# A change to a kernel

A Trainium2 kernel in raw Bass. Each change is traced through the code before it is run; then its result is given, and at the end why.

## The inputs

From the reference program:

~~~python
D_MODEL = 1024
BATCH = 1
SEQ = 512
DEPTH = 1
DEC_BATCH = 8
DEC_SEQ = 1
PAST_LEN = 1024
PAGE_SIZE = 128
MIX_WIDTH = D_MODEL
MLA_WIDTH = D_MODEL // 2
POOL_WIDTH = MIX_WIDTH - MLA_WIDTH
MLA_HEADS = 4
V_HEAD = MLA_WIDTH // MLA_HEADS
QK_NOPE = 128
QK_ROPE = 64
Q_LORA = 384
KV_LORA = 256
MLA_SCALE = (QK_NOPE + QK_ROPE) ** -0.5
Q_BLOCK = 128
POOL_WINDOWS = (2, 4, 8, 16)
POOL_GROUPS = len(POOL_WINDOWS)
POOL_GROUP_W = POOL_WIDTH // POOL_GROUPS
POOL_STATE = max(POOL_WINDOWS) - 1
N_MEM = 256
MEM_HEADS = 4
MEM_HEAD_DIM = D_MODEL // MEM_HEADS
MEM_SCALE = MEM_HEAD_DIM ** -0.5
D_FF = -(-8 * D_MODEL // (3 * 256)) * 256
IN_WIDTH = Q_LORA + KV_LORA + QK_ROPE + POOL_WIDTH
ROPE_THETA = 10000.0
EPS = 1e-6
kernel_name = "hymba_mla_pool_memxattn_step"
~~~

The reference program's inputs, by name, type and shape:

~~~text
x_prompt: float32 [1, 512, 1024]
x_sample: float32 [8, 1, 1024]
mem_prompt: float32 [1, 256, 1024]
cache_kv_latent: float32 [1, 80, 128, 256]
cache_k_rope: float32 [1, 80, 128, 64]
cache_pool: float32 [1, 8, 15, 512]
cache_mem_k: float32 [1, 8, 256, 4, 256]
cache_mem_v: float32 [1, 8, 256, 4, 256]
page_table: int32 [8, 8]
norm_mix: float32 [1, 1024]
w_in: float32 [1, 1024, 1216]
q_norm: float32 [1, 384]
w_uq: float32 [1, 384, 768]
kv_norm: float32 [1, 256]
w_uk: float32 [1, 256, 4, 128]
w_uv: float32 [1, 256, 4, 128]
w_pool: float32 [1, 4, 128, 128]
pool_scale: float32 [1, 512]
w_out: float32 [1, 1024, 1024]
norm_x: float32 [1, 1024]
mem_norm: float32 [1, 1024]
w_xq: float32 [1, 1024, 1024]
w_mk: float32 [1, 1024, 1024]
w_mv: float32 [1, 1024, 1024]
w_xo: float32 [1, 1024, 1024]
norm_ffn: float32 [1, 1024]
w_gate: float32 [1, 1024, 2816]
w_up: float32 [1, 1024, 2816]
w_down: float32 [1, 2816, 1024]
norm_final: float32 [1024]
~~~

## The kernel

This version passes the check below. Parts that the changes do not touch are left out, as marked.

~~~python
from contextlib import ExitStack
import numpy as np
import concourse.bass as bass
from concourse import mybir
F32 = mybir.dt.float32
F32R = mybir.dt.float32r
I32 = mybir.dt.int32
U32 = mybir.dt.uint32
ALU = mybir.AluOpType
ACT = mybir.ActivationFunctionType
AX = mybir.AxisListType.X
P = 128
D = 1024
KD = D // P
TP = 512
NB = 8
T = TP + NB
# ... lines 18 to 20 left out
NH = 4
QL, KVL, RP, PW = 384, 256, 64, 512
NOPE = 128
QH = NOPE + RP
KQ = QL // P
PAGE, NPG = 128, 8
NPHYS = 80
TPP = PAGE * NPG // P
# ... lines 29 to 33 left out
NST = 15
EPS = 1e-6
MLA_SCALE = float(QH) ** -0.5
MEM_SCALE = float(MD) ** -0.5
# ... lines 38 to 46 stand in the diff
S_UV = S_POOL + 1
S_OUT = S_UV + 1
S_MK = S_OUT + KD
S_MV = S_MK + KD
# ... lines 51 to 58 left out
        self.at = {k: n for n, k in enumerate(keys)}
# ... lines 60 to 64 left out
def bank_order():
# ... lines 66 to 84 left out
    us = units()
    for n, (h, i) in enumerate(us):
        o += [("pt", h, i)]
        if i == 0 and h:
            o += [("uv", h - 1)]
        if n + 2 < len(us):
            o += [("s",) + us[n + 2]]
        if i == 1 and h + 1 < NH:
            o += [("ql", h + 1, 0), ("ql", h + 1, 1)]
# ... lines 94 to 101 stand in the diff
            o += [("mt", k) for k in range(4)]
    for j in range(16):
        o += [("mm", j)]
        if j >= 2 and j % 2 == 0:
# ... lines 106 to 127 left out
def val_order():
# ... lines 129 to 148 left out
    o += [("qx", p, f) for p in (0, 1) for f in (0, 1)]
    o += [("pm", g) for g in range(4)]
    o += [("qr", p, f) for p in (0, 1) for f in (0, 1)]
    o += [("qls",), ("sprod",)]
    us = units()
# ... lines 154 to 160 stand in the diff
            o += [("ms", "mem"), ("memn",)]
    o += [("ms", "nx", f) for f in (0, 1)]
    for m in range(KD):
        o += [("xq", m, f) for f in (0, 1)]
# ... lines 165 to 176 left out
def split_order():
# ... lines 178 to 193 left out
    o += [("ql", 0, 0), ("ql", 0, 1)]
    for h, i in units():
        o += [("pt", h, i)]
        if i == 0 and h:
            o += [("uv", h - 1)]
        if i == 1 and h + 1 < NH:
# ... lines 200 to 206 stand in the diff
            o += [("mt", k) for k in range(4)]
    for j in range(16):
        if j < 8:
            o += [("mm", j)]
# ... lines 211 to 220 left out
ROOTS = ["n1", "nq", "nkv", "mem", "nx", "nf", "nz"]
def in_value(m, f):
    if m < 3:
        return ("cq", m, f)
# ... lines 225 to 231 stand in the diff
    "in": in_value, "un": lambda h, f: ("qn", h, f), "ur": lambda p, f: ("qx", p, f), "qls": lambda: ("qls",),
    "o": lambda m, f: ("xo1", m, f), "xq": lambda m, f: ("xq", m, f), "xo": lambda m, f: ("xo2", m, f),
    "g": lambda j, f: ("gv", j, f), "d": lambda m, f: ("xo3", m, f),
}
def build(nc, a, consts, outs):
    (y_p, y_s, o_kvp, o_krp, o_poolp, o_mk, o_mv, o_kvs, o_krs, o_pools) = outs
    BANK, VAL, SPLIT = Order(bank_order()), Order(val_order()), Order(split_order())
    ctx = ExitStack()
    with ctx:
        base = -(-nc.sbuf_base // 64) * 64
        RB = T * 4
        where = {"at": base}
        def take(n):
            at = where["at"]
            where["at"] = at + -(-n // 32) * 32
            assert where["at"] <= nc.sbuf_usable_end, where["at"]
            return at
        def at(name, shape, dt, offset):
            return nc.alloc_sbuf_tensor_at(name, [P] + shape, dt, offset=offset)
        def keep(name, shape, dt=F32):
            return at(name, shape, dt, take(4 * int(np.prod(shape))))
        xT = keep("xT", [KD, T])
        wraw = keep("wraw", [RAW, 1024])
        whi = keep("whi", [SPL, 1024], F32R)
        wlo = keep("wlo", [SPL, 1024], F32R)
# ... lines 257 to 265 stand in the diff
        rstd_q = keep("rstd_q", [T])
        acc = keep("acc", [T])
        sq = keep("sq", [TH])
        tmp = keep("tmp", [4, TH])
        qls = keep("qls", [2, NH, NB])
        stat = keep("stat", [4, 2])
        cstat = keep("cstat", [4, 2, 4])
# ... lines 273 to 283 stand in the diff
        a0 = take(16 * RB)
        A_hi = at("A_hi", [KD, T], F32R, a0)
        A_lo = at("A_lo", [KD, T], F32R, a0 + KD * RB)
        g0 = where["at"]
        g1 = nc.sbuf_usable_end
        where["at"] = g0
        rope_c = keep("rope_c", [T])
        rope_s = keep("rope_s", [T])
        cT = keep("cT", [2, T])
        kr = keep("kr", [T])
        o_keys = where["at"]
# ... lines 295 to 298 left out
        o_cn = where["at"]
        cn_hi = keep("cn_hi", [4, KVL], F32R)
        cn_lo = keep("cn_lo", [4, KVL], F32R)
        o_wuk = where["at"]
# ... lines 303 to 305 left out
        o_cq = take(6 * RB)
# ... lines 307 to 310 left out
        o_ring = take(20480)
# ... lines 312 to 316 left out
        o_ol = take(4 * RB)
# ... lines 318 to 320 left out
        qx = at("qx", [2, T], F32, o_ol)
        rstd_kv = at("rstd_kv", [T], F32, o_ol + 2 * RB)
        krx = at("krx", [T], F32, o_ol + 3 * RB)
        o_b1, o_b2, o_b3 = b0, b0 + 4 * RB, b0 + 12 * RB
# ... lines 325 to 334 left out
        c_nat = at("c_nat", [4, KVL], F32, o_b3)
        kr_nat = at("kr_nat", [4, RP], F32, o_b3 + 4096)
        smp_nat = at("smp_nat", [KVL + RP], F32, o_b3 + 5120)
# ... lines 338 to 355 stand in the diff
        mT_hi = at("mT_hi", [KD, NMEM], F32R, g0)
        mT_lo = at("mT_lo", [KD, NMEM], F32R, g0 + KD * NMEM * 4)
        m_nat = at("m_nat", [2, D], F32, g0 + 2 * KD * NMEM * 4)
# ... lines 359 to 381 left out
        sig = keep("sig", [2, TH])
        upv = keep("upv", [2, TH])
        hv = keep("hv", [2, TH])
# ... lines 385 to 391 stand in the diff
        bank_free = [sem(f"bank_free{i}") for i in range(RING)]
        w_loaded = [sem(f"w_loaded{i}") for i in range(RAW)]
        w_hi, w_lo = sem("w_hi"), sem("w_lo")
        down_used = sem("down_used")
        val = sem("val")
        hi, lo = sem("hi"), sem("lo")
        root = sem("root")
        sums = sem("sums")
        dve_step, act_step, gp_step = sem("dve_step"), sem("act_step"), sem("gp_step")
        consts_in, gains_in, x_in, wuk_in, cp_in, rope_in, ids_in, mem_in = (
            sem(n) for n in ("consts_in", "gains_in", "x_in", "wuk_in", "cp_in", "rope_in", "ids_in", "mem_in"))
        ones_set, pads_set = sem("ones_set"), sem("pads_set")
        winsum = sem("winsum")
# ... lines 405 to 411 stand in the diff
        mem_sq = sem("mem_sq")
        s_exp, c_exp = sem("s_exp"), sem("c_exp")
        sig_set = sem("sig_set")
        qcs_set = sem("qcs_set")
        stored = sem("stored")
        kv_st = sem("kv_st")
        y_st = [sem(f"y_st{i}") for i in range(2)]
        def gain(row):
            return gT[:, row:row + 1]
        def full(eng, key):
            n = BANK[key]
            eng.wait_ge(bank_full[n % RING], n // RING + 1)
            return ps[:, n % RING]
# ... lines 425 to 430 left out
        def freed(eng, key):
            if key[0] in BY_LOW:
                eng.wait_ge(lo, SPLIT[key] + 1)
            elif key[0] in BY_VALUE:
                eng.wait_ge(val, VAL[BY_VALUE[key[0]](*key[1:])] + 1)
            else:
                eng.wait_ge(bank_free[BANK[key] % RING], free_count[key])
        def frees(ins, key):
            assert key in free_count
            ins.then_inc(bank_free[BANK[key] % RING], 1)
# ... lines 441 to 503 left out
        def _(sp):
            def load_w(s):
# ... lines 506 to 509 left out
                for c0, width, src in parts:
                    sp.dma_start(view[:, :, c0:c0 + width], src).then_inc(w_loaded[s % RAW], 16)
# ... lines 512 to 515 left out
            row = 0
            for name, n in (("norm_mix", 8), ("norm_x", 8), ("norm_ffn", 8), ("norm_final", 8), ("mem_norm", 8),
                            ("pool_scale", 4), ("q_norm", 3), ("kv_norm", 2)):
                g = a[name] if name == "norm_final" else a[name][0]
                sp.dma_start(gains[row:row + n, :], g.rearrange("(c p) -> c p", p=P)).then_inc(gains_in, 16)
# ... lines 521 to 530 left out
            sp.dma_start(small[:, :], consts[:, c + 2 * T:]).then_inc(rope_in, 16)
            for i in range(NPG):
                rows = slice(i * P // NPG, (i + 1) * P // NPG)
# ... lines 534 to 538 left out
            sp.wait_ge(lo, SPLIT["uvs",] + 1)
# ... lines 540 to 544 left out
            for n in range(2 * NB):
# ... lines 546 to 549 left out
                src = a["cache_mem_k" if n < NB else "cache_mem_v"][0, n % NB]
                sp.dma_start(kv_ring[:, n % K3, :, :], src.rearrange("(p m) h d -> p m (h d)", m=2)).then_inc(kv_in[n % K3], 16)
# ... lines 552 to 558 left out
        def _(gp):
            steps, done = [0], [0]
            def step(ins):
                steps[0] += 1
                ins.then_inc(gp_step, 1)
                gp.wait_ge(gp_step, steps[0])
            gp.memset(ones[:, :], 1.0).then_inc(ones_set, 1)
            gp.wait_ge(ones_set, 1)
            def squares(norm, src, chunks, at_):
                prev = {"n1": None, "nq": "n1", "nkv": "nq", "nx": "nkv", "nf": "nx", "nz": "nf"}[norm]
                for c in range(chunks):
                    for f in (0, 1):
                        if norm == "n1":
                            gp.wait_ge(val, VAL["x1", c] + 1 if f == 0 else VAL["xs1",] + 1)
                        else:
                            gp.wait_ge(val, VAL[src, c, f] + 1)
# ... lines 575 to 580 left out
                        else:
                            step(gp.tensor_tensor(sq[:, :], x, x, ALU.mult))
                            ins = gp.tensor_tensor(acc[:, c0:c1], acc[:, c0:c1], sq[:, :], ALU.add)
                            if c == chunks - 1:
                                ins.then_inc(sums, 1)
                                done[0] += 1
                                gp.wait_ge(sums, done[0])
# ... lines 588 to 591 left out
            gp.memset(up[:, :, 0:NST], 0.0).then_inc(pads_set, 1)
            gp.wait_ge(pads_set, 1)
            squares("nq", "cq", 3, lambda c: cq[:, c, :])
            squares("nkv", "ckv", 2, lambda c: cT[:, c, :])
            gp.wait_ge(ids_in, 16 * NPG)
            gp.wait_ge(rope_in, 16 * 3)
            gp.tensor_scalar(row_ids[:, :], page_ids[:, :], float(PAGE // TPP), row_in_page[:, 0:1],
                             ALU.mult, ALU.add).then_inc(rows_known, 1)
            gp.wait_ge(rows_known, 1)
            full(gp, ("in", 9, 1))
            for i, t in enumerate((qr_hi, qr_lo)):
                for h in range(NH):
                    r0 = RP * (1 - h % 2)
                    gp.memset(t[r0:r0 + RP, h, :].bitcast(F32), 0.0).then_inc(pads_set, 1)
                    gp.wait_ge(pads_set, NH * i + h + 2)
            for g in range(4):
                gp.wait_ge(val, VAL["up", g, 1] + 1)
                if g:
                    gp.wait_ge(val, VAL["pm", g - 1] + 1)
                src = up[:, g, :]
                n = NST + T
                for lvl in range(g + 1):
                    d = 1 << lvl
                    dst = (ws1, ws2)[(g - lvl) % 2]
                    ins = gp.tensor_tensor(dst[:, 2 * d - 1:n], src[:, 2 * d - 1:n], src[:, d - 1:n - d], ALU.add)
                    if lvl == g:
                        ins.then_inc(winsum, 1)
                        gp.wait_ge(winsum, g + 1)
# ... lines 620 to 625 stand in the diff
                if b == 0:
# ... lines 627 to 649 stand in the diff
        @block.scalar
        def _(act):
            splits = [0]
# ... lines 653 to 660 left out
            def high(key, dst, src, scale=1.0):
                assert SPLIT[key] == splits[0], key
                splits[0] += 1
                act.activation(dst, src, ACT.Copy, scale=scale).then_inc(hi, 1)
            def after(key):
                act.wait_ge(val, VAL[key] + 1)
            def stage(key, dst, src):
                frees(act.activation(dst, src, ACT.Copy), key)
# ... lines 669 to 737 left out
            act.dma_start(o_kvs[0].rearrange("b t r -> (b t) r"), smp_nat[0:NB, 0:KVL]).then_inc(stored, 16)
            act.dma_start(o_krs[0].rearrange("b t r -> (b t) r"), smp_nat[0:NB, KVL:KVL + RP]).then_inc(stored, 16)
# ... lines 740 to 746 left out
            us = units()
            def exps(n):
# ... lines 749 to 751 left out
                frees(act.activation(prob[:, n % 2, 0:(i + 1) * P], b[:, 0:(i + 1) * P], ACT.Exp,
                                     bias=stat[:, 1, n % 2:n % 2 + 1], scale=MLA_SCALE,
                                     accum_out=stat[:, 2, n % 2:n % 2 + 1]), ("s", h, i))
            exps(0)
            for n, (h, i) in enumerate(us):
# ... lines 757 to 761 left out
                if i == 0 and h:
                    high(("uv", h - 1), A_hi[:, h - 1, 0:TP], full(act, ("uv", h - 1)))
                if i == 1 and h + 1 < NH:
                    for r in (0, 1):
                        high(("ql", h + 1, r), ql_hi[:, r, :], full(act, ("ql", h + 1, r)))
                if i == 3:
# ... lines 768 to 783 stand in the diff
                if m == 1:
                    act.wait_ge(mem_in, 32)
                    for t in (0, 1):
                        act.activation(m_sq[:, t, :], m_nat[:, t, :], ACT.Square, accum_out=mem_ss[:, t:t + 1]).then_inc(mem_sq, 1)
                for f, (c0, c1) in enumerate(HALF):
                    after(("xo1", m, f))
# ... lines 790 to 796 left out
            def rows(n):
# ... lines 798 to 805 left out
                if j == 3:
                    freed(act, ("mn", n))
                    dst = (o_mk, o_mv)[n // 4][0, 0].rearrange("(t p) h d -> p t (h d)", p=P)
                    act.dma_start(dst, kv_nat[:, :, :]).then_inc(kv_st, 16)
# ... lines 810 to 827 left out
            def cexps(h):
                after(("cnegm", h))
                for ip in (0, 1):
                    b = full(act, ("cs", h, ip))
                    for i in (0, 1):
                        c = 2 * ip + i
                        ins = act.activation(Pc[:, h % 2, ip, i, :], b[:, i * NMEM:(i + 1) * NMEM], ACT.Exp,
                                             bias=cstat[:, 1, h % 2, c:c + 1], scale=MEM_SCALE,
                                             accum_out=cstat[:, 2, h % 2, c:c + 1])
# ... lines 837 to 847 left out
            act.activation(Pcs[:, :, :, :], Dc[:, :, :, :], ACT.Exp, scale=MEM_SCALE).then_inc(c_exp, 1)
# ... lines 849 to 869 left out
            for t in range(5):
# ... lines 871 to 877 left out
                dst = y_p[0, t * P:(t + 1) * P, :] if t < 4 else y_s.rearrange("b t d -> (b t) d")
                act.dma_start(dst, y_nat[0:n, t % 2, :]).then_inc(y_st[t % 2], 16)
            assert splits[0] == len(SPLIT.at)
        @block.vector
        def _(dve):
            steps, splits, vals = [0], [0], [0]
            def step(ins):
                steps[0] += 1
                ins.then_inc(dve_step, 1)
                dve.wait_ge(dve_step, steps[0])
            def value(key, ins):
                assert VAL[key] == vals[0], key
                vals[0] += 1
                ins.then_inc(val, 1)
            def own(key):
                dve.wait_ge(val, VAL[key] + 1)
            def settle():
                dve.wait_ge(val, vals[0])
                if splits[0]:
                    dve.wait_ge(lo, splits[0])
# ... lines 898 to 901 left out
            def low(key, dst, src, high, g=None):
                assert SPLIT[key] == splits[0], key
                splits[0] += 1
                dve.wait_ge(hi, SPLIT[key] + 1)
                rest(dst, src, high, g).then_inc(lo, 1)
# ... lines 907 to 918 left out
            def add_residual(key, out_key, m, f):
                c0, c1 = HALF[f]
                b = full(dve, key)
                settle()
                ins = dve.tensor_tensor(xT[:, m, c0:c1], b[:, 0:TH], xT[:, m, c0:c1], ALU.add)
                value(out_key, ins)
            def scaled(key, dst, r, f, out_key):
                c0, c1 = HALF[f]
                b = full(dve, key)
# ... lines 928 to 934 stand in the diff
            b = full(dve, ("xs",))
            ins = dve.tensor_copy(xT[:, :, TP:T], b[:, 0:KD * NB].rearrange("p (c n) -> p c n", c=KD))
            value(("xs1",), ins)
            for c in range(KD):
                ins = dve.tensor_copy(xT[:, c, 0:TP], full(dve, ("xt", c)))
                value(("x1", c), ins)
# ... lines 941 to 961 left out
            for m in range(10):
# ... lines 963 to 965 left out
                for f, (c0, c1) in enumerate(HALF):
                    if m < 3:
                        dst, key = cq[:, m, c0:c1], ("cq", m, f)
                    elif m < 5:
                        dst, key = cT[:, m - 3, c0:c1], ("ckv", m - 3, f)
                    elif m == 5:
                        dst, key = krx[:, c0:c1], ("krx", f)
                    else:
                        dst, key = up[:, m - 6, NST + c0:NST + c1], ("up", m - 6, f)
# ... lines 975 to 1022 left out
            for g in range(4):
                for f, (c0, c1) in enumerate(HALF):
                    low(("py", g, f), A_lo[:, 4 + g, c0:c1], full(dve, ("py", g, f))[:, 0:TH], A_hi[:, 4 + g, c0:c1],
                        gain(G_PS + g))
                if g < 2:
                    for f in (0, 1):
# ... lines 1029 to 1036 stand in the diff
                        low(("qr", g, f), qr_lo[RP:P, 2 * g + 1, c0:c1], qx[RP:P, g, c0:c1], qr_hi[RP:P, 2 * g + 1, c0:c1])
            for t in range(4):
                low(("cn", t), cn_lo[:, t, :], c_nat[:, t, :], cn_hi[:, t, :])
            ins = dve.tensor_copy(qls[:, :, :, :], full(dve, ("qls",))[:, 0:2 * NH * NB].rearrange("p (r h b) -> p r h b", r=2, h=NH))
            value(("qls",), ins)
            own(("qls",))
            def over_heads(x):
# ... lines 1044 to 1053 stand in the diff
            us = units()
            def maxes(n):
                h, i = us[n]
                b = full(dve, ("s", h, i))
                settle()
                step(dve.tensor_tensor(b[:, i * P:(i + 1) * P], b[:, i * P:(i + 1) * P], mask[:, :], ALU.add))
                step(dve.reduce_max(stat[:, 0, n % 2:n % 2 + 1], b[:, 0:(i + 1) * P], AX))
                value(("negm", h, i), dve.tensor_scalar(stat[:, 1, n % 2:n % 2 + 1], stat[:, 0, n % 2:n % 2 + 1],
                                                        -MLA_SCALE, None, ALU.mult))
            maxes(0)
            dve.wait_ge(stored, 16 * 7)
            for n, (h, i) in enumerate(us):
                if n + 1 < len(us):
                    maxes(n + 1)
                freed(dve, ("s", h, i))
                step(dve.reciprocal(stat[:, 3, n % 2:n % 2 + 1], stat[:, 2, n % 2:n % 2 + 1]))
                value(("pn", h, i), dve.tensor_scalar(prob[:, n % 2, 0:(i + 1) * P], prob[:, n % 2, 0:(i + 1) * P],
                                                      stat[:, 3, n % 2:n % 2 + 1], None, ALU.mult))
# ... lines 1072 to 1075 left out
                if i == 0 and h:
                    low(("uv", h - 1), A_lo[:, h - 1, 0:TP], full(dve, ("uv", h - 1)), A_hi[:, h - 1, 0:TP])
                if i == 1 and h + 1 < NH:
                    for r in (0, 1):
                        low(("ql", h + 1, r), ql_lo[:, r, :], full(dve, ("ql", h + 1, r)), ql_hi[:, r, :])
                if i == 3:
# ... lines 1082 to 1094 stand in the diff
                ins = dve.reduce_max(cols[0:NB * NH, 2].rearrange("p b h -> p (b h)")[:, 0:1], b[0:NB * NH, 0:P], AX)
                frees(ins, mxt)
                freed(dve, mxt)
                value(diag_key, dve.tensor_scalar(diag[0:NB * NH, :], ident[0:NB * NH, 0:NB * NH],
                                                  cols[0:NB * NH, 2].rearrange("p b h -> p (b h)")[:, 0:1], None, ALU.mult))
                b = full(dve, mxb)
                frees(dve.tensor_copy(cols[:, 3].rearrange("p b h -> p (b h)"), b[:, 0:NB * NH]), mxb)
# ... lines 1102 to 1136 stand in the diff
                    add_residual(("o", m, f), ("xo1", m, f), m, f)
                for f, (c0, c1) in enumerate(HALF):
                    low(("xo1", m, f), B_lo[:, m, c0:c1], xT[:, m, c0:c1], B_hi[:, m, c0:c1], gain(G_X + m))
                if m == 1:
                    dve.wait_ge(mem_sq, 2)
                    value(("ms", "mem"), dve.tensor_scalar(mem_ss[:, 2:4], mem_ss[:, 0:2], 1.0 / D, EPS, ALU.mult, ALU.add))
# ... lines 1143 to 1146 left out
                    for k in range(4):
                        b = full(dve, ("mt", k))
                        dve.wait_ge(hi, SPLIT["mt", k] + 1)
# ... lines 1150 to 1152 left out
            def rows(n):
# ... lines 1154 to 1253 left out
        def _(pe):
            uses, order = [0], bank_order()
            def out(key):
                n = BANK[key]
                assert n == uses[0], key
                uses[0] += 1
                if n >= RING:
                    freed(pe, order[n - RING])
                return ps[:, n % RING]
            def filled(ins, key):
                ins.then_inc(bank_full[BANK[key] % RING], 1)
            def after(key):
                pe.wait_ge(val, VAL[key] + 1)
            def split(key):
                pe.wait_ge(lo, SPLIT[key] + 1)
# ... lines 1269 to 1393 left out
            def up_values(h):
                split(("pv", h, 1))
                b = out(("uv", h))
                for r in (0, 1):
                    ins = mm3(b, w(S_UV, r, h * P), (ol_hi[:, r, :], ol_lo[:, r, :]), r == 0, r == 1)
                filled(ins, ("uv", h))
            us = units()
            latent_queries(0)
# ... lines 1402 to 1408 stand in the diff
                b = out(("pt", h, i))
                after(("pn", h, i))
                for j in range(i + 1):
                    ins = pe.transpose(b[:, j * P:(j + 1) * P], prob[:, n % 2, j * P:(j + 1) * P], ident[:, :])
                filled(ins, ("pt", h, i))
                if i == 0 and h:
                    up_values(h - 1)
                if n + 2 < len(us):
                    scores(*us[n + 2])
                if i == 1 and h + 1 < NH:
                    latent_queries(h + 1)
# ... lines 1420 to 1459 stand in the diff
                filled(pe.transpose(b[0:NB * NH, 0:P], cols[:, 3].rearrange("p b h -> p (b h)"), ident[:, :]), mxt)
                b = out(mxb)
                after(dg)
                filled(pe.matmul(b[:, 0:NB * NH], ones[0:NB * NH, :], diag[0:NB * NH, :], start=True, stop=True), mxb)
# ... lines 1464 to 1480 stand in the diff
                    ins = mm3(b[:, h * NB:(h + 1) * NB], w(S_UV, r, h * P), (ols_hi[:, r, h, :], ols_lo[:, r, h, :]), r == 0, r == 1)
            filled(ins, ("uvs",))
            split(("uvs",))
            A = lambda c0, c1: [(A_hi[:, k, c0:c1], A_lo[:, k, c0:c1]) for k in range(KD)]
# ... lines 1485 to 1498 left out
            def rows(n):
# ... lines 1500 to 1623 left out
def constants():
    f = np.float32
    perm = np.zeros((P, P), f)
# ... lines 1627 to 1629 left out
    mask = np.where(k <= q, f(0), f(BIG))
    half = RP // 2
    inv = np.power(f(10000.0), -(np.arange(half, dtype=f) / f(half))).astype(f)
    pos = np.concatenate([np.arange(TP), np.full(NB, PAGE * NPG)]).astype(f)
    ang = (inv[:, None] * pos[None, :]).astype(f)
    cos, sin = np.cos(ang).astype(f), np.sin(ang).astype(f)
    rcnt = np.ones((4, 16), f)
    for g, win in enumerate(WINDOWS):
# ... lines 1638 to 1645 stand in the diff
    nc = _bacc.Bacc("TRN2", target_bir_lowering=False, num_devices=1)
    arrays, aps = {}, {}
    for name in _INS:
        x = np.ascontiguousarray(inputs[name])
        arrays[f"in_{name}_dram"] = x
        aps[name] = nc.dram_tensor(f"in_{name}_dram", x.shape, mybir.dt.from_np(x.dtype), kind="ExternalInput").ap()
# ... lines 1652 to 1658 left out
~~~

## The check

Each version is built for the chip and then run in the instruction-level simulator with its race detector on. The run must end, and the outputs must be finite and agree with the reference within bounds. A version can fail by a data race, a semaphore race, a deadlock, NaN or inf, wrong values, a read of memory that it has not written, or a refusal by the build. The simulator fills memory that was never written with NaN and refuses most reads of bytes that still belong to an earlier tile. The race detector takes semaphore waits and drains, with what follows from them, as order. Queue order serves between TensorE's matmuls and transposes, except in the row-tile case below; on another engine it does not order a compute instruction's write after an earlier compute instruction's read, whatever the distance. It also counts as data races, when nothing orders them, two engines on one PSUM bank and 32-partition quadrant, reads included; two matmuls from different row tiles of one tiling mode into one bank and quadrant; and two Pool instructions in which different Q7 cores both read or both write the same 16 partitions, the cores being counted from each operand's start partition. A wait on an engine's compute instruction covers its earlier compute instructions. Most reads of SBUF or PSUM bytes last written under another tensor's name are refused, padding included.

## Change 1, to the kernel above

~~~diff
--- before.py
+++ after.py
@@ -38,9 +38,10 @@
 BIG = -3.0e38
 G_MIX, G_X, G_FFN, G_FIN, G_MEM, G_PS, G_Q, G_KV = 0, 8, 16, 24, 32, 40, 44, 47
 NG = 49
-NC_CONST = 3 * P + 2 * T + 4 * 16 + 1
+NC_CONST = 3 * P + 2 * T + 4 * 16 + 1 + NB
+SQ = 32
 RAW, SPL = 2, 3
-RING = 6
+RING = 7
 S_IN = 0
 S_UQ = S_IN + 10
 S_POOL = S_UQ + 3
@@ -94,8 +95,7 @@
         if i == 3:
             o += [("pv", h, 0), ("pv", h, 1)]
     o += [("uv", NH - 1)]
-    o += [("tb", b, k) for b in range(NB) for k in range(5)]
-    o += [("mxt",), ("mxb",), ("tot",), ("uvs",)]
+    o += [("own",)] + [("sc", b) for b in range(NB)] + [("ot",), ("uvs",)]
     for m in range(KD):
         o += [("o", m, f) for f in (0, 1)]
         if m == 1:
@@ -154,7 +154,7 @@
     o += [("negm",) + us[0]]
     for n, u in enumerate(us):
         o += [("negm",) + v for v in us[n + 1:n + 2]] + [("pn",) + u]
-    o += [("mx",), ("diag",), ("dif",), ("sum",), ("pnorm",), ("osum",)]
+    o += [("turned", b) for b in range(NB)] + [("bias",), ("own_p",), ("spread_p",), ("rows",)]
     for m in range(KD):
         o += [("xo1", m, f) for f in (0, 1)]
         if m == 1:
@@ -200,7 +200,7 @@
             o += [("ql", h + 1, 0), ("ql", h + 1, 1)]
         if i == 3:
             o += [("pv", h, 0), ("pv", h, 1)]
-    o += [("uv", NH - 1), ("osum",), ("uvs",)]
+    o += [("uv", NH - 1), ("ot",), ("uvs",)]
     for m in range(KD):
         o += [("xo1", m, f) for f in (0, 1)]
         if m == 1:
@@ -225,7 +225,7 @@
     if m < 5:
         return ("ckv", m - 3, f)
     return ("krx", f) if m == 5 else ("up", m - 6, f)
-BY_LOW = ("wuk", "py", "ql", "pt", "uv", "pv", "uvs", "mt", "cpt", "cpv")
+BY_LOW = ("ot", "wuk", "py", "ql", "pt", "uv", "pv", "uvs", "mt", "cpt", "cpv")
 BY_VALUE = {
     "ssq": lambda norm, f: ("ms", norm, f),
     "gain": lambda: ("gT",), "xs": lambda: ("xs1",), "xt": lambda c: ("x1", c), "cp": lambda: ("cpT",),
@@ -257,9 +257,10 @@
         ident = keep("ident", [P])
         perm = keep("perm", [P])
         mask = keep("mask", [P])
-        small = keep("small", [4 * 16 + 1])
+        small = keep("small", [4 * 16 + 1 + NB])
         rcnt = small[:, 0:4 * 16].rearrange("p (g n) -> p g n", g=4)
-        row_in_page = small[:, 4 * 16:]
+        row_in_page = small[:, 4 * 16:4 * 16 + 1]
+        is_sample = small[:, 4 * 16 + 1:]
         ones = keep("ones", [P])
         gT = keep("gT", [64])
         rstd = keep("rstd", [T])
@@ -273,11 +274,11 @@
         mem_ss = keep("mem_ss", [4])
         cols = keep("cols", [8, NB, NH])
         diag = keep("diag", [NB * NH])
-        osv = keep("osv", [2, NH, NB])
         ps_ = keep("ps_", [4, NB])
         page_ids = keep("page_ids", [NB], I32)
         row_ids = keep("row_ids", [NB], U32)
-        own_c = keep("own_c", [2, NB])
+        own_c = keep("own_c", [2, NB, NH])
+        srow = keep("srow", [16])
         b0 = take(16 * RB)
         B_hi = at("B_hi", [KD, T], F32R, b0)
         B_lo = at("B_lo", [KD, T], F32R, b0 + KD * RB)
@@ -338,18 +339,25 @@
         us_nat = at("us_nat", [PW], F32, g0)
         ut_nat = at("ut_nat", [PW], F32, g0 + RB)
         CB, RPB = TPP * KVL * 4, TPP * RP * 4
-        c_at = [o_ring, o_ring + CB, g0, o_wuk, o_keys, o_b3, o_cn, o_cq]
+        c_at = [o_ring, o_ring + CB, g0, o_keys, o_b3, o_cn, o_cq, o_ol]
         r_at = [o_ring + 2 * CB, o_ring + 2 * CB + RPB, g0 + CB, o_keys + CB, o_keys + CB + RPB, o_cq + CB,
                 o_cq + CB + RPB, o_ring + 2 * CB]
         past_c = [at(f"past_c{b}", [TPP, KVL], F32, c_at[b]) for b in range(NB)]
         past_r = [at(f"past_r{b}", [TPP, RP], F32, r_at[b]) for b in range(NB)]
-        cTs = at("cTs", [2, 2, TPP, P], F32, b0)
-        rTs = at("rTs", [2, TPP // 2, P], F32, b0 + 16384)
-        Dm = at("Dm", [NB, TPP, NH], F32, b0 + 20480)
-        Pm = at("Pm", [NB, TPP, NH], F32, b0 + 21504)
-        ols_hi = at("ols_hi", [2, NH, NB], F32R, b0 + 22528)
-        ols_lo = at("ols_lo", [2, NH, NB], F32R, b0 + 22784)
-        qrs = at("qrs", [NB, 2, NH], F32, take(256))
+        turned_c = at("turned_c", [2, TPP, KVL // SQ, SQ], F32, b0)
+        turned_r = at("turned_r", [2, TPP, RP // SQ, SQ], F32, b0 + 2 * CB)
+        o_s = b0 + 2 * (CB + RPB)
+        NK = (KVL + RP) // SQ
+        q_diag = at("q_diag", [NK, P // SQ, NB, NH], F32, o_wuk)
+        S = at("S", [TPP, SQ], F32, o_s)
+        own_nat = at("own_nat", [KVL], F32, o_s + 1024)
+        PT = at("PT", [TPP, NB, NH], F32, o_s + 2048)
+        o_rows = at("o_rows", [KVL], F32, o_wuk + NK * P * 4)
+        PS = TPP * SQ + NH
+        P_pad = at("P_pad", [NB * PS], F32, b0)
+        ols_hi = at("ols_hi", [2, NH, NB], F32R, o_s + 3072)
+        ols_lo = at("ols_lo", [2, NH, NB], F32R, o_s + 3328)
+        qrs = at("qrs", [NB, NH], F32, take(128))
         where["at"] = g0
         q_hi = keep("q_hi", [KD, TP], F32R)
         q_lo = keep("q_lo", [KD, TP], F32R)
@@ -385,7 +393,7 @@
         yT = at("yT", [KD, T], F32, b0)
         y_nat = at("y_nat", [2, D], F32, b0 + KD * RB)
         ps = ctx.enter_context(nc.psum_tensor("ps", [P, 8, 512], F32))
-        accS, accO = ps[:, 6], ps[:, 7]
+        accO = ps[:, RING]
         def sem(name):
             return ctx.enter_context(nc.semaphore(name))
         bank_full = [sem(f"bank_full{i}") for i in range(RING)]
@@ -405,7 +413,9 @@
         rows_known = sem("rows_known")
         c_in = [sem(f"c_in{b}") for b in range(NB)]
         own_set = sem("own_set")
-        past_scored = sem("past_scored")
+        q_built = sem("q_built")
+        pad_set = sem("pad_set")
+        scored = sem("scored")
         past_mixed = sem("past_mixed")
         kv_in = [sem(f"kv_in{i}") for i in range(K3)]
         v_used = sem("v_used")
@@ -620,6 +630,17 @@
                     else:
                         step(ins)
                     src = dst
+            def spread_queries():
+                full(gp, ("ql", NH - 1, 1))
+                gp.memset(q_diag[:, :, :, :, :], 0.0).then_inc(q_built, 1)
+                gp.wait_ge(q_built, 1)
+                for i in range(P // SQ):
+                    for k in range(P // SQ):
+                        src = qls[SQ * k:SQ * (k + 1)].rearrange("p r h b -> p r b h")
+                        gp.tensor_copy(q_diag[SQ * i:SQ * (i + 1), k:KVL // SQ:P // SQ, i, :, :], src).then_inc(q_built, 1)
+                    for k in range(RP // SQ):
+                        gp.tensor_copy(q_diag[SQ * i:SQ * (i + 1), KVL // SQ + k, i, :, :],
+                                       qrs[SQ * k:SQ * (k + 1)]).then_inc(q_built, 1)
             c_rows = a["cache_kv_latent"][0].rearrange("n (p j) r -> (n p) (j r)", j=TPP)
             r_rows = a["cache_k_rope"][0].rearrange("n (p j) r -> (n p) (j r)", j=TPP)
             for b in range(NB):
@@ -627,23 +648,23 @@
                     gp.wait_ge(lo, SPLIT["pm", 3] + 1)
                     full(gp, ("ut",))
                 elif b == 2:
-                    gp.wait_ge(own_set, 1)
+                    gp.wait_ge(own_set, 2)
                     gp.wait_ge(stored, 16 * 7)
                     freed(gp, ("snew",))
                 elif b == 3:
-                    full(gp, ("ql", NH - 1, 1))
+                    spread_queries()
+                    full(gp, ("s", NH - 1, 3))
                 elif b == 4:
-                    full(gp, ("s", NH - 1, 3))
-                elif b == 5:
                     full(gp, ("pv", NH - 1, 1))
-                if b == 3:
-                    full(gp, ("s", NH - 1, 3))
-                if b == NB - 1:
-                    full(gp, ("tb", 0, 4))
+                elif b == NB - 1:
+                    full(gp, ("uv", NH - 1))
+                    gp.wait_ge(val, VAL["turned", 0] + 1)
                 for dst, src in ((past_c[b], c_rows), (past_r[b], r_rows)):
                     n = src.shape[1]
                     gp.indirect_dma_start(dst.rearrange("p j r -> p (j r)") , None, src[:, :],
                                           bass.IndirectOffsetOnAxis(row_ids[:, :][:, b:b + 1], 0)).then_inc(c_in[b], 16)
+            full(gp, ("sc", NB - 1))
+            gp.memset(P_pad[:, :], 0.0).then_inc(pad_set, 1)
             squares("nx", "xo1", KD, lambda c: xT[:, c, :])
             squares("nf", "xo2", KD, lambda c: xT[:, c, :])
             squares("nz", "xo3", KD, lambda c: xT[:, c, :])
@@ -768,16 +789,12 @@
                     for r in (0, 1):
                         high(("pv", h, r), ol_hi[:, r, :], full(act, ("pv", h, r)))
             high(("uv", NH - 1), A_hi[:, NH - 1, 0:TP], full(act, ("uv", NH - 1)))
-            for b in range(NB):
-                for k in (0, 1):
-                    stage(("tb", b, k), cTs[:, b % 2, 0, 4 * k:4 * k + 4, :],
-                          full(act, ("tb", b, k)).rearrange("p (j t) -> p j t", j=4))
-                stage(("tb", b, 4), rTs[:, b % 2, :, :], full(act, ("tb", b, 4)).rearrange("p (j t) -> p j t", j=4))
-            after(("dif",))
-            act.activation(Pm[:, :, :, :], Dm[:, :, :, :], ACT.Exp, scale=MLA_SCALE).then_inc(s_exp, 1)
-            act.activation(cols[:, 5], cols[:, 4], ACT.Exp, scale=MLA_SCALE).then_inc(s_exp, 1)
-            after(("osum",))
-            high(("osum",), ols_hi[:, :, :, :], osv[:, :, :, :])
+            stage(("own",), own_nat[0:SQ, :], full(act, ("own",))[0:SQ, 0:KVL])
+            after(("bias",))
+            act.activation(S[:, :, :], S[:, :, :], ACT.Exp, bias=srow[:, 5:6], scale=MLA_SCALE,
+                           accum_out=srow[:, 6:7]).then_inc(s_exp, 1)
+            act.activation(srow[0:SQ, 8:9], srow[0:SQ, 7:8], ACT.Exp, bias=srow[0:SQ, 5:6], scale=MLA_SCALE).then_inc(s_exp, 1)
+            high(("ot",), ols_hi[:, :, :, :], full(act, ("ot",))[:, 0:2 * SQ].rearrange("p (r b h) -> p r h b", r=2, b=NB))
             high(("uvs",), A_hi[:, 0:NH, TP:T], full(act, ("uvs",))[:, 0:NH * NB].rearrange("p (h b) -> p h b", h=NH))
             for m in range(KD):
                 split_w(S_OUT + m + 2)
@@ -928,7 +945,7 @@
                 settle()
                 ins = dve.tensor_tensor(dst, b[:, 0:TH], r[:, c0:c1], ALU.mult)
                 value(out_key, ins)
-            step(dve.memset(qrs[:, :, :, :], 0.0))
+            step(dve.memset(qrs[:, :, :], 0.0))
             ins = dve.tensor_copy(gT[:, 0:NG], full(dve, ("gain",))[:, 0:NG])
             value(("gT",), ins)
             own(("gT",))
@@ -1029,8 +1046,7 @@
                         rope(qx[:, g, :], qx[:, g, :], ("rotq", g, f), f, ("qr", g, f))
                     own(("qr", g, 1))
                     for h in (0, 1):
-                        for half in (0, 1):
-                            dve.tensor_copy(qrs[RP * half:RP * half + RP, :, half, 2 * g + h], qx[RP * h:RP * h + RP, g, TP:T])
+                        dve.tensor_copy(qrs[0:RP, :, 2 * g + h], qx[RP * h:RP * h + RP, g, TP:T])
                     for f, (c0, c1) in enumerate(HALF):
                         dve.wait_ge(hi, SPLIT["qr", g, f] + 1)
                         rest(qr_lo[0:RP, 2 * g, c0:c1], qx[0:RP, g, c0:c1], qr_hi[0:RP, 2 * g, c0:c1])
@@ -1044,10 +1060,11 @@
                 return x.unsqueeze(2).to_broadcast([P, NB, NH])
             dve.tensor_tensor(cols[:, 0], qls[:, 0].rearrange("p h b -> p b h"), over_heads(cT[:, 0, TP:T]), ALU.mult)
             dve.tensor_tensor(cols[:, 1], qls[:, 1].rearrange("p h b -> p b h"), over_heads(cT[:, 1, TP:T]), ALU.mult)
-            step(dve.tensor_tensor(cols[:, 2], qrs[:, :, 0, :], over_heads(kr[:, TP:T]), ALU.mult))
+            step(dve.tensor_tensor(cols[:, 2], qrs[:, :, :], over_heads(kr[:, TP:T]), ALU.mult))
             step(dve.tensor_tensor(cols[:, 0], cols[:, 0], cols[:, 1], ALU.add))
             value(("sprod",), dve.tensor_tensor(cols[:, 0], cols[:, 0], cols[:, 2], ALU.add))
-            dve.tensor_copy(own_c[:, :, :], cT[:, :, TP:T]).then_inc(own_set, 1)
+            for r in (0, 1):
+                dve.tensor_copy(own_c[:, r], over_heads(cT[:, r, TP:T])).then_inc(own_set, 1)
             for r in (0, 1):
                 low(("ql", 0, r), ql_lo[:, r, :], full(dve, ("ql", 0, r)), ql_hi[:, r, :])
             split_w(S_UV + 2)
@@ -1082,13 +1099,62 @@
                     for r in (0, 1):
                         low(("pv", h, r), ol_lo[:, r, :], full(dve, ("pv", h, r)), ol_hi[:, r, :])
                 if n == 0:
-                    frees(dve.tensor_copy(cols[:, 1].rearrange("p b h -> p (b h)"), full(dve, ("snew",))[:, 0:NB * NH]), ("snew",))
+                    frees(dve.tensor_copy(srow[0:SQ, 7:8], full(dve, ("snew",))[0:SQ, 0:1]), ("snew",))
             low(("uv", NH - 1), A_lo[:, NH - 1, 0:TP], full(dve, ("uv", NH - 1)), A_hi[:, NH - 1, 0:TP])
+            groups = [slice(SQ * i, SQ * (i + 1)) for i in range(P // SQ)]
+            def gather_rows(column):
+                for i, g in enumerate(groups):
+                    ins = dve.tensor_copy(srow[0:SQ, i:i + 1], srow[g, column:column + 1])
+                step(ins)
+            def turn(b):
+                dve.wait_ge(c_in[b], 32)
+                if b >= 2:
+                    full(dve, ("sc", b - 2))
+                else:
+                    full(dve, ("s", NH - 1, 3))
+                dve.transpose(turned_c[:, b % 2].rearrange("p j k t -> p (j k t)"), past_c[b].rearrange("p j r -> p (j r)"))
+                value(("turned", b), dve.transpose(turned_r[:, b % 2].rearrange("p j k t -> p (j k t)"),
+                                                   past_r[b].rearrange("p j r -> p (j r)")))
+            def own_scores(b):
+                x = full(dve, ("sc", b))[:, 0:TPP * SQ].rearrange("p (j t) -> p j t", j=TPP)
+                m = is_sample[:, b:b + 1]
+                if b == 0:
+                    ins = dve.tensor_scalar(S[:, :, :], x, m, None, ALU.mult)
+                else:
+                    ins = dve.scalar_tensor_tensor(S[:, :, :], x, m, S[:, :, :], ALU.mult, ALU.add)
+                frees(ins, ("sc", b))
+                freed(dve, ("sc", b))
+            turn(0)
+            turn(1)
             for b in range(NB):
-                for k in (2, 3):
-                    frees(dve.tensor_copy(cTs[:, b % 2, 1, 4 * (k - 2):4 * (k - 2) + 4, :],
-                                          full(dve, ("tb", b, k)).rearrange("p (j t) -> p j t", j=4)), ("tb", b, k))
-            dve.wait_ge(past_scored, 1)
+                own_scores(b)
+                if b + 2 < NB:
+                    turn(b + 2)
+            freed(dve, ("snew",))
+            step(dve.tensor_reduce(srow[:, 4:5], S[:, :, :].rearrange("p j t -> p (j t)"), AX, ALU.max))
+            gather_rows(4)
+            step(dve.reduce_max(srow[0:SQ, 9:10], srow[0:SQ, 0:4], AX))
+            step(dve.tensor_tensor(srow[0:SQ, 9:10], srow[0:SQ, 9:10], srow[0:SQ, 7:8], ALU.max))
+            step(dve.tensor_scalar(srow[0:SQ, 10:11], srow[0:SQ, 9:10], -MLA_SCALE, None, ALU.mult))
+            for g in groups:
+                ins = dve.tensor_copy(srow[g, 5:6], srow[0:SQ, 10:11])
+            value(("bias",), ins)
+            dve.wait_ge(s_exp, 2)
+            value(("own_p",), dve.tensor_scalar(diag[0:SQ, :], ident[0:SQ, 0:SQ], srow[0:SQ, 8:9], None, ALU.mult))
+            step(dve.transpose(PT[:, :, :, :].rearrange("p j b h -> p (j b h)"), S[:, :, :].rearrange("p j t -> p (j t)")))
+            dve.wait_ge(pad_set, 1)
+            pad = P_pad[:, :].rearrange("p (b x) -> p b x", x=PS)[:, :, 0:TPP * SQ].rearrange("p b (j c) -> p b j c", c=SQ)
+            value(("spread_p",), dve.tensor_copy(pad[:, :, :, 0:NH], PT[:, :, :, :].rearrange("p j b h -> p b j h")))
+            gather_rows(6)
+            step(dve.tensor_reduce(srow[0:SQ, 9:10], srow[0:SQ, 0:4], AX, ALU.add))
+            step(dve.tensor_tensor(srow[0:SQ, 9:10], srow[0:SQ, 9:10], srow[0:SQ, 8:9], ALU.add))
+            step(dve.reciprocal(srow[0:SQ, 10:11], srow[0:SQ, 9:10]))
+            dve.wait_ge(past_mixed, 1)
+            value(("rows",), dve.tensor_scalar(o_rows[0:SQ, :], accO[0:SQ, 0:KVL], srow[0:SQ, 10:11], None, ALU.mult))
+            low(("ot",), ols_lo[:, :, :, :], full(dve, ("ot",))[:, 0:2 * SQ].rearrange("p (r b h) -> p r h b", r=2, b=NB),
+                ols_hi[:, :, :, :])
+            low(("uvs",), A_lo[:, 0:NH, TP:T], full(dve, ("uvs",))[:, 0:NH * NB].rearrange("p (h b) -> p h b", h=NH),
+                A_hi[:, 0:NH, TP:T])
             def column_max(S, n, mxt, mxb, mx_key, diag_key):
                 value(mx_key, dve.tensor_reduce(cols[:, 3], S.rearrange("p b j h -> p b h j"), AX, ALU.max))
                 b = full(dve, mxt)
@@ -1102,35 +1168,6 @@
                 freed(dve, mxb)
             def inner(x, n):
                 return x.unsqueeze(2).to_broadcast([P, NB, n, NH])
-            S = accS[:, 0:NB * TPP * NH].rearrange("p (b j h) -> p b j h", b=NB, j=TPP)
-            freed(dve, ("snew",))
-            column_max(S, TPP, ("mxt",), ("mxb",), ("mx",), ("diag",))
-            step(dve.tensor_tensor(cols[:, 3], cols[:, 3], cols[:, 1], ALU.max))
-            dve.tensor_tensor(cols[:, 4], cols[:, 1], cols[:, 3], ALU.subtract)
-            settle()
-            value(("dif",), dve.tensor_tensor(Dm[:, :, :, :], S, inner(cols[:, 3], TPP), ALU.subtract))
-            dve.wait_ge(s_exp, 2)
-            value(("sum",), dve.tensor_reduce(cols[:, 6], Pm[:, :, :, :].rearrange("p b j h -> p b h j"), AX, ALU.add))
-            b = full(dve, ("tot",))
-            ins = dve.tensor_tensor(cols[:, 7], b[:, 0:NB * NH].rearrange("p (b h) -> p b h", b=NB), cols[:, 5], ALU.add)
-            frees(ins, ("tot",))
-            freed(dve, ("tot",))
-            step(dve.reciprocal(cols[:, 7], cols[:, 7]))
-            dve.tensor_tensor(cols[:, 5], cols[:, 5], cols[:, 7], ALU.mult)
-            value(("pnorm",), dve.tensor_tensor(Pm[:, :, :, :], Pm[:, :, :, :], inner(cols[:, 7], TPP), ALU.mult))
-            own(("pnorm",))
-            for r in (0, 1):
-                step(dve.tensor_tensor(osv[:, r].rearrange("p h b -> p b h"), cols[:, 5], over_heads(own_c[:, r, :]), ALU.mult))
-            dve.wait_ge(past_mixed, 1)
-            O = accO[:, 0:2 * NB * NH].rearrange("p (r b h) -> p r h b", r=2, b=NB)
-            for r in (0, 1):
-                ins = dve.tensor_tensor(osv[:, r], O[:, r], osv[:, r], ALU.add)
-                if r == 0:
-                    step(ins)
-            value(("osum",), ins)
-            low(("osum",), ols_lo[:, :, :, :], osv[:, :, :, :], ols_hi[:, :, :, :])
-            low(("uvs",), A_lo[:, 0:NH, TP:T], full(dve, ("uvs",))[:, 0:NH * NB].rearrange("p (h b) -> p h b", h=NH),
-                A_hi[:, 0:NH, TP:T])
             for m in range(KD):
                 split_w(S_OUT + m + 2)
                 for f in (0, 1):
@@ -1402,7 +1439,7 @@
             scores(*us[0])
             scores(*us[1])
             after(("sprod",))
-            filled(pe.matmul(out(("snew",))[:, 0:NB * NH], ones[:, :], cols[:, 0].rearrange("p b h -> p (b h)"),
+            filled(pe.matmul(out(("snew",))[0:SQ, 0:1], cols[:, 0].rearrange("p b h -> p (b h)"), ones[:, 0:1],
                              start=True, stop=True), ("snew",))
             weights(S_UV)
             for n, (h, i) in enumerate(us):
@@ -1420,40 +1457,34 @@
                 if i == 3:
                     values(h)
             up_values(NH - 1)
-            def turn(b):
-                pe.wait_ge(c_in[b], 32)
-                for k in range(4):
-                    r, j0 = k // 2, 4 * (k % 2)
-                    dst = out(("tb", b, k))
-                    for j in range(4):
-                        ins = pe.transpose(dst[:, j * P:(j + 1) * P], past_c[b][:, j0 + j, r * P:(r + 1) * P], ident[:, :])
-                    filled(ins, ("tb", b, k))
-                dst = out(("tb", b, 4))
-                for j in range(4):
-                    ins = pe.transpose(dst[:, j * P:(j + 1) * P],
-                                       past_r[b][:, 2 * j:2 * j + 2, :].rearrange("p a r -> p (a r)"), ident[:, :])
-                filled(ins, ("tb", b, 4))
-            def past_scores(b):
-                u = b % 2
-                for k in range(5):
-                    freed(pe, ("tb", b, k))
+            b = out(("own",))
+            pe.wait_ge(own_set, 2)
+            for r in (0, 1):
+                ins = pe.transpose(b[0:SQ, r * P:(r + 1) * P], own_c[:, r].rearrange("p b h -> p (b h)"), ident[:, :])
+            filled(ins, ("own",))
+            pe.wait_ge(q_built, 1 + (P // SQ) * (P // SQ + RP // SQ))
+            for b in range(NB):
+                dst = out(("sc", b))[:, 0:TPP * SQ].rearrange("p (j t) -> p j t", j=TPP)
+                after(("turned", b))
+                for k in range(NK):
+                    x = turned_c[:, b % 2, :, k, :] if k < KVL // SQ else turned_r[:, b % 2, :, k - KVL // SQ, :]
+                    ins = pe.matmul(dst, q_diag[:, k].rearrange("p i b h -> p (i b h)"), x, start=(k == 0), stop=(k == NK - 1))
+                filled(ins, ("sc", b))
+            after(("own_p",))
+            freed(pe, ("own",))
+            pe.matmul(accO[0:SQ, 0:KVL], diag[0:SQ, :], own_nat[0:SQ, :], start=True, stop=False)
+            after(("spread_p",))
+            for b in range(NB):
                 for j in range(TPP):
-                    c = (b * TPP + j) * NH
-                    for r in (0, 1):
-                        pe.matmul(accS[:, c:c + NH], cTs[:, u, r, j, :], qls[:, r, :, b],
-                                  start=(b == 0 and j == 0 and r == 0), stop=False, skip_group_check=True)
-                    if j % 2:
-                        c -= NH
-                        ins = pe.matmul(accS[:, c:c + 2 * NH], rTs[:, u, j // 2, :],
-                                        qrs[:, b, :, :].rearrange("p a h -> p (a h)"),
-                                        start=False, stop=(b == NB - 1 and j == TPP - 1), skip_group_check=True)
-                if b == NB - 1:
-                    ins.then_inc(past_scored, 1)
-            turn(0)
-            for b in range(NB):
-                if b + 1 < NB:
-                    turn(b + 1)
-                past_scores(b)
+                    c = b * TPP * SQ + j * SQ
+                    ins = pe.matmul(accO[0:SQ, 0:KVL], P_pad[:, c:c + SQ], past_c[b][:, j, :],
+                                    start=False, stop=(b == NB - 1 and j == TPP - 1))
+            ins.then_inc(past_mixed, 1)
+            b = out(("ot",))
+            after(("rows",))
+            for r in (0, 1):
+                ins = pe.transpose(b[:, r * SQ:(r + 1) * SQ], o_rows[0:SQ, r * P:(r + 1) * P], ident[0:SQ, 0:SQ])
+            filled(ins, ("ot",))
             def softmax_sums(mxt, mx, mxb, dg, tot, total):
                 b = out(mxt)
                 after(mx)
@@ -1464,17 +1495,7 @@
                 b = out(tot)
                 after(total)
                 filled(pe.matmul(b[:, 0:NB * NH], ones[:, :], cols[:, 6].rearrange("p b h -> p (b h)"), start=True, stop=True), tot)
-            softmax_sums(("mxt",), ("mx",), ("mxb",), ("diag",), ("tot",), ("sum",))
-            after(("pnorm",))
-            for b in range(NB):
-                for r in (0, 1):
-                    c = (r * NB + b) * NH
-                    for j in range(TPP):
-                        ins = pe.matmul(accO[:, c:c + NH], past_c[b][:, j, r * P:(r + 1) * P], Pm[:, b, j, :],
-                                        start=(b == 0 and r == 0 and j == 0), stop=(b == NB - 1 and r == 1 and j == TPP - 1),
-                                        skip_group_check=True)
-            ins.then_inc(past_mixed, 1)
-            split(("osum",))
+            split(("ot",))
             b = out(("uvs",))
             for h in range(NH):
                 for r in (0, 1):
@@ -1638,8 +1659,9 @@
         rcnt[g] = f(1) / np.minimum(win, np.arange(16) + 1).astype(f)
     rcnt = np.broadcast_to(rcnt.reshape(1, 64), (P, 64))
     row = (np.arange(P) % (PAGE // TPP)).astype(f)[:, None]
+    is_sample = (np.arange(P)[:, None] % (NB * NH) // NH == np.arange(NB)).astype(f)
     return np.ascontiguousarray(np.concatenate(
-        [np.eye(P, dtype=f), perm, mask, np.concatenate([cos] * 4), np.concatenate([-sin, sin] * 2), rcnt, row], 1, dtype=f))
+        [np.eye(P, dtype=f), perm, mask, np.concatenate([cos] * 4), np.concatenate([-sin, sin] * 2), rcnt, row, is_sample], 1, dtype=f))
 def kernel(**inputs):
     import concourse.bacc as _bacc
     from concourse.bass_utils import run_bass_kernel_spmd as _run
~~~

### Trace

1. Hunks in order.
   - Constants: `NC_CONST` gains 8, `SQ = 32`, `RING` 6 to 7.
   - Orders: `tb/mxt/mxb/tot` become `own`, `sc` 0-7 and `ot`. Values become `turned` 0-7, `bias`, `own_p`, `spread_p`, `rows`. Split `osum` becomes `ot`, also in `BY_LOW`.
   - SBUF: `small` is wider, `osv` goes, `own_c` holds heads, `srow` is new. `c_at` moves, and `turned_*`, `q_diag`, `S`, `own_nat`, `PT`, `o_rows`, `P_pad` are new; `qrs` shrinks.
   - PSUM: `accS` goes, `accO` is bank 7.
   - Semaphores: `q_built`, `pad_set`; `own_set` reaches 2; `past_scored` goes.
   - Pool: `spread_queries`, moved DMA waits, `P_pad` memset.
   - ACT, DVE, PE: new sample attention. The constants gain `is_sample`.

2. Space in the b0 block. RB = 2080, so 16·RB = 33280. `turned_c` is 16384 B, `turned_r` 4096, hence `o_s = b0+20480`. S, `own_nat` and PT take 1024 each, `ols_hi/lo` 256 each, ending at b0+24064. `o_b3` is b0+24960, and `past_c4` ends at b0+33152. `P_pad` is 8·260·4 = 8320 B over `turned_c`. No overlap between live tensors except that one, taken in step 7. Persistent growth is +32 (`small`), +192 (`own_c`), +64 (`srow`), −256 (`osv`), so 32 B; `qrs` gives back 128. The total cannot be formed.

3. Gathered pages. `past_c7` at `o_ol` is 8192 B of 8320. Do `ol_hi/ol_lo` readers finish first? `full(gp, ("uv", NH - 1))` comes after the last `up_values`, which waited on both splits of `pv`. `past_r7` shares bytes with `past_r0`, whose only reader is `turn(0)`; `gp.wait_ge(val, VAL["turned", 0] + 1)` covers it. `past_c3` at `o_keys` waits for `full(gp, ("s", NH - 1, 3))`, the last scores. `past_c4`, `past_c5` and `past_c6` go behind `pv(3,1)`. The aliases at `o_cq` are in lines left out.
   `past_c2` at g0 and `past_r2` right behind it lie over cT and kr: `own_set` 2 follows both `own_c` copies and the stepped product.

4. `spread_queries`. The memset covers all 10·128 floats, then a wait for 1. Copies number 4·(4+2) = 24, so PE's `1 + 4 * 6 = 25` is exact. `q_diag` at `o_wuk` is 5120 B and `o_rows` 1024 more; the old `past_c3` used 8192 there behind the same `ql(3,1)`. Are qls and qrs finished? PE waited for `sprod` before `snew`, and `ql(3,1)` comes later, so yes.
   Pool cores: the memset writes partitions 32i with core 2i, the copies with core 0. The wait between orders these. Among copies, sources starting at 32k are always read by cores 0 and 1 in the same way, and destinations of one i by the same cores. The Trainium skill warns that Pool instructions are no barrier between cores; here no copy reads another's output.

5. Scores layout. The DVE transpose works on 32×32 blocks, so `turned_c[32i+a, j, k, t] = past_c[32i+t, j, 32k+a]`. `q_diag[32i+a, k, i, b, h]` is latent 32k+a: the slice `k:8:4` takes k and k+4, matching r = 0, 1. The product has row (i,b,h) and column (j,t), the score of page row 32i+t. Rope k = 8, 9 uses qrs partitions 0-63. Output is 256 fp32, half a bank, with start at k=0 and stop at k=9. `is_sample[p,b]` is p%32//4 == b, which selects rows of sample b. `small[:, 65:]` has 8 columns, the amount added to `NC_CONST`.

6. Turning. Trip 0: `c_in[0]` 32, `turned` 0. Trip 2: `full(dve, ("sc", 0))` before slot 0 is overwritten. Trip 7: waits sc5, slot 1. DVE order is turn 0, turn 1, own 0, turn 2, ..., own 5, turn 7, own 6, own 7, so values run 0-7 as in `val_order`. Does `S` accumulate with an unsynchronised read after write? Each trip ends in `freed(dve, ("sc", b))` on its own increment. PE reads `past_c[b]` later; the DMA is ordered through `turned`.

7. `P_pad`. The Pool memset follows `full(gp, ("sc", NB - 1))`, so all reads of `turned_c` are done. DVE writes after `pad_set`. An element is at 260b+32j+h; the window starts at 256b+32j, so it sits at column 4b+h, below 32. Another (b',j') lands in window 8b'+j', so windows stay clean. The last window ends at 2048 of 2080, all memset. `PT[32i+t, j, (b,h)] = S[32i+(b,h), j, t]` matches page row p.

8. Softmax. `srow` col 4 is the row max; the four gathers fill cols 0-3, `step` waits on the last and so covers them. Col 7 is the own score: `snew` is now lhsT cols (128×32) by ones (128×1), row (b,h), matching `[0:SQ, 0:1]`. Col 10 gets −scale·max and is copied to col 5 in four groups. Is the later `reciprocal` into col 10 a write after an unwaited read? ACT waits for `bias`, then `s_exp` 2 is waited on by DVE, which orders the copies first. Cols 0-3 are rewritten after a stepped reduce. Col 6 is ACT's accumulator, also behind `s_exp`.

9. Mixing. `own_nat` is ACT's copy; `freed(pe, ("own",))` covers it. The first matmul has K=32 at row 0 with start=True; the next 64 have K=128 at row 0. Do these count as row tiles in conflict on bank 7? The check names different row tiles of one tiling mode; these are one 32-row and one full-height tile, both at row position 0, so that clause is not met. start clears quadrant 0 of bank 7 once, nothing restarts it, and accumulation is sound. DVE reads after `past_mixed`. Division by the total, own term included in both numerator and sum, is right.

10. `ot`. Two K=32 transposes give [128, 32] each; ACT's high reads first, DVE's low waits on `hi`, so no bank collision. The `(r b h) -> r h b` view has three free dimensions, as `Dm` minus its broadcast had before on DVE. `ols_hi` is indexed as [r,h,b] by `uvs`.

11. Bank order. PE calls `out` for own, sc 0-7, ot, uvs, as listed. `own`, `sc` use `frees` once each. The ring takes bank 6, whose printed `accS` users are all gone; uses in left-out lines cannot be seen. B_hi/B_lo writes for `xo1` follow `rows`, hence the last read of `P_pad`. `diag` is rewritten only after `past_mixed`. No wait cycle shows: Pool's last DMA waits only on uv(3) and turned 0.

12. Weighing. No printed line gives a race, a wrong index or an unwritten read. The riskiest new access is `P_pad` over `turned_c`, closed by `full(gp, ("sc", NB - 1))` and `dve.wait_ge(pad_set, 1)`. Remaining doubt lies in hidden aliases at `o_cq`, in the one looser ring slot, and in the mixed K=32/K=128 accumulation. The version is expected to pass.

Verdict before the run: it passes the check (chance of passing: 77 in 100).

### Result

The version failed with a data race.

~~~text
RaceCondition: Serialization hazard (Pool instruction with Q7 core 2 reading SBUF partitions 32-47 then Pool instruction with Q7 core 0 reading SBUF partitions 32-47): the earlier instruction completes at semaphore $139 >= 32 and engine Pool has only waited for $139 >= 0 when the current instruction issues; two Q7 cores both reading, or both writing, the same 16 SBUF partitions at the same time can corrupt data and hang the Pool engine (seen on trn2 hardware). Make the Pool engine wait for the earlier instruction's completion before it issues the current one.
Earlier instruction:
I-689 :  PL DMACopy out=[dt.float32@past_r0_136_set:[[512, 128], [1, 512]]] in=[dt.float32@in_cache_k_rope_dram_set:[[512, 1280], [1, 512]], dt.uint32@row_ids_72_set:[[8, 128], [1, 1]], R[Pool_last_index_687]] queue=qPoolDynamic mode=Copy oob_is_err=True cce_op=AluOpType.bypass single_packet=False ant_dge_precooked=False  update:S[c_in0]+=16
Current instruction:
I-709 :  PL TensorCopy out=[dt.float32@q_diag_146_set+128:[[1280, 32], [512, 2], [1, 32]]] in=[dt.float32@qls_64_set+2048:[[64, 32], [32, 2], [1, 8], [8, 4]]]  update:S[q_built]++1
~~~

## Trying a fix

The message pairs two reads. I-689 is the `past_r0` gather: Pool reads its offsets `row_ids` on all partitions, so core 2 reads 32-47, and it completes at `c_in0` 32, which Pool never awaits. I-709 is a `spread_queries` copy whose source is `qls[32:64]`; cores count from the start partition, so core 0 reads 32-47. The new copies with k above 0 set this off. Gathers 0 to 2 all precede them with no wait. The reverse order has the same slip: gather 3 follows the 24 copies unawaited, and the `P_pad` memset follows their shifted writes. A repair can wait for `c_in[0..2]` to reach 32 each before the copies and for `q_built` to reach 1 + 24 = 25 after them. Inside `spread_queries` both sides are closed and the copies stay on Pool.

~~~diff
--- before.py
+++ after.py
@@ -635,4 +635,6 @@
                 gp.memset(q_diag[:, :, :, :, :], 0.0).then_inc(q_built, 1)
                 gp.wait_ge(q_built, 1)
+                for b_ in range(3):
+                    gp.wait_ge(c_in[b_], 32)
                 for i in range(P // SQ):
                     for k in range(P // SQ):
@@ -642,4 +644,5 @@
                         gp.tensor_copy(q_diag[SQ * i:SQ * (i + 1), KVL // SQ + k, i, :, :],
                                        qrs[SQ * k:SQ * (k + 1)]).then_inc(q_built, 1)
+                gp.wait_ge(q_built, 1 + (P // SQ) * (P // SQ + RP // SQ))
             c_rows = a["cache_kv_latent"][0].rearrange("n (p j) r -> (n p) (j r)", j=TPP)
             r_rows = a["cache_k_rope"][0].rearrange("n (p j) r -> (n p) (j r)", j=TPP)
~~~

Each of the three earlier pages gets two gathers of 16, so 32 is reached without help from a later instruction, and 25 is the exact total that PE also awaits. Among the copies every 16-partition group keeps one core. No new cycle or space appears. What remains is a second fault behind the first: an alias of `turned_c` or a gathered page with a tensor in a left-out line, or the 32-row matmul beside full-height ones on bank 7. Chance of passing: 68 in 100.

The patched version passed the check.

The pass confirms that waiting for `c_in[0]` to `c_in[2]` and for `q_built` removes the reported hazard and uncovers no other; the patched version was not run on a chip. It cures the fault, but gives up overlap: copies wait for gathers 0 to 2, gather 3 for all copies. "the `P_pad` memset follows their shifted writes" is no open slip: `full(gp, ("sc", NB - 1))` already implied PE's wait for 25. The hunks were not tested separately.

## Why change 1 failed

The check's rule, which the message repeats, counts two Pool instructions as a race when different Q7 cores both read, or both write, the same 16 partitions and nothing orders them. Before the change the printed Pool code had no copy from a shifted source beside the gathers. `full(gp, ("ql", NH - 1, 1))` gives no order here, since PE's work up to there does not involve `c_in`.

On a chip, two cores on one 16-partition block is a real trn2 hazard. Whether core 2 reads the offsets of an indirect DMA rests on the message. The Trainium skill's DMA page gives descriptor generation to a pair of Q7 cores, so harm from this pair is unclear.

The trace in hindsight. Step 4 went wrong. It compared the copies with the memset and with each other, and closed on "here no copy reads another's output". That last remark tests only a stale read, while the check also forbids two cores both reading one block. The comparison of cores just before it is right for the copies.

The step never made that comparison with the Pool instructions outside the helper. Setting the source `qls[SQ * k:SQ * (k + 1)]` with k = 1 beside the `row_ids` operand of the gathers, and looking for a `gp.wait_ge` on `c_in`, would have shown the fault.

The same step missed the other side: gather 3 followed the copies with no Pool wait that covers `q_built`, since PE waits for it only after the last `up_values`. By the same rule that is a second hazard. The patched version closes it, but no run tested it alone.

Step 4 also said that the old `past_c3` went to `o_wuk` "behind the same `ql(3,1)`". The removed lines show that it waited for `full(gp, ("s", NH - 1, 3))` as well, so the new memset there runs behind a weaker wait. The patched version keeps that weaker wait and passes, so it did not cause the failure.

Step 12's "No printed line gives a race" repeated the miss of step 4. Its doubt about mixed K = 32 and K = 128 accumulation was unfounded for this check: the patched version keeps it.

To carry over. When a change adds or moves a Pool instruction, and it or another Pool instruction has an operand that starts above partition 0, compare the core-to-partition maps, reads and writes apart, of every such pair that no wait, direct or through another engine, orders. Include the offset operands of indirect DMAs.
